# A change to a kernel

A Trainium2 kernel in Tile for eight cores. Each change is traced through the code before it is run; then its result is given, and at the end why.

## The inputs

From the reference program:

~~~python
D_MODEL = 1024
BATCH = 1
SEQ = 1024
DEPTH = 1
D_MIX = D_MODEL
D_A = D_MIX // 2
D_B = D_MIX - D_A
CHUNK = 128
H_A = 4
HD_A = D_A // H_A
H_B = 4
HD_B = D_B // H_B
CONV_W = 31
D_FF = 4 * D_MODEL
IN_COLS = 2 * D_A + 2 * D_B
EPS = 1e-6
DEPTH_2 = 2
N_A_LAYERS = DEPTH_2 // 2
N_B_LAYERS = DEPTH_2 - N_A_LAYERS
QB = 128
DA_HEAD_DIM = 64
DA_HEADS = D_MODEL // (2 * DA_HEAD_DIM)
DA_QK = DA_HEADS * 2 * DA_HEAD_DIM
DA_V = DA_HEADS * 2 * DA_HEAD_DIM
DA_IN = 2 * DA_QK + DA_V + DA_V
LAMBDA_INIT = tuple(0.8 - 0.6 * math.exp(-0.3 * l) for l in range(N_A_LAYERS))
SB_HEAD_DIM = 64
SB_HEADS = D_MODEL // SB_HEAD_DIM
SB_W = SB_HEADS * SB_HEAD_DIM
SB_IN = SB_W + SB_W
ROPE_THETA = 500000.0
ROT_DIM = DA_HEAD_DIM // 4
RMS_EPS = 1e-6
_drawn_inputs = setup_float32
def setup_float32(seed=0):
    out = dict(first_inputs(seed))
    for name, value in second_inputs(seed + 1).items():
        if name != "x":
            out[name + "_2"] = value
    return out
def setup_float32(seed=0):
    import zlib
    import numpy as np
    out = dict(_drawn_inputs(seed))
    spreads = {}
    factors = {'sgu_ln_g': 3.856,
     'sgu_ln_b': 8.0,
     'conv_ln_b': 4.939,
     'a_norm_2': 4.021,
     'a_q_norm_2': 8.0,
     'a_k_norm_2': 8.0,
     'a_lq1_2': 7.542,
     'a_lk1_2': 5.4,
     'a_lk2_2': 4.772,
     'a_subln_2': 6.245,
     'kv_norm_2': 7.005,
     'b_norm_2': 7.102}
    for name, (base, spread) in spreads.items():
        noise = np.random.default_rng([zlib.crc32(name.encode()), seed]).standard_normal(out[name].shape)
        drawn = base * np.exp(spread * noise) if base else spread * noise
        out[name] = __import__('jax').numpy.asarray(drawn.astype(out[name].dtype))
    for name, factor in factors.items():
        out[name] = (out[name] * factor).astype(out[name].dtype)
    return out
def setup_inputs():
    return {k: jnp.asarray(v).astype(jnp.bfloat16) for k, v in setup_float32(0).items()}
~~~

## The kernel

This version passes the check below. Parts that the changes do not touch are left out, as marked.

~~~python
import math
import numpy as np
import concourse.bass as bass
import concourse.tile as tile
from concourse import mybir
from concourse.kernels.custom_comms.mesh import (
    tile_mesh_allgather_device,
    tile_mesh_alltoall_device,
)
F32 = mybir.dt.float32
BF = mybir.dt.bfloat16
FH = mybir.dt.float16
ACT = mybir.ActivationFunctionType
ALU = mybir.AluOpType
AX = mybir.AxisListType
P = 128
EPS = 1e-6
LAMBDA_INIT = 0.8 - 0.6 * math.exp(0.0)
# ... lines 19 to 22 left out
def kernel(tc: tile.TileContext, ins: dict, outs: list) -> None:
# ... lines 24 to 31 left out
    cs_t = nc.inline_tensor(np.ascontiguousarray(cs))
# ... lines 33 to 37 left out
    masks_np = np.concatenate(
# ... lines 39 to 45 left out
        axis=1,
# ... lines 47 to 49 left out
    with ExitStack() as ctx:
        const = ctx.enter_context(tc.sbuf_pool(name="const", bufs=1))
        wp = ctx.enter_context(tc.sbuf_pool(name="wp", bufs=10))
# ... lines 53 to 61 left out
        eye = const.tile([P, P], F32, name="eye")
# ... lines 63 to 65 left out
        def bcast(name, src, n):
            t = const.tile([P, n], BF, name=name)
            nc.sync.dma_start(out=t[:], in_=src.partition_broadcast(P))
            return t
        def wcols(src, c0, n=512, eng=None):
            t = wp.tile([P, 8, n], BF, name="w")
            (eng or nc.sync).dma_start(
                out=t[:], in_=src[:, c0 : c0 + n].rearrange("(k p) c -> p k c", p=P)
            )
            return t
        g1 = bcast("g1", ins["norm1_g"][0], 1024)
        w_in = ins["w_in"][0]
        w_gate = wcols(w_in, 1536)
        w_val = wcols(w_in, 1024)
        rowc = const.tile([1, 1024], BF, name="rowc")
        nc.sync.dma_start(out=rowc[:, 0:512], in_=ins["conv_b"][0:1, :])
        nc.sync.dma_start(out=rowc[:, 512:1024], in_=ins["sgu_b"][0:1].rearrange("o h t -> o (h t)"))
        vec = const.tile([8, P], BF, name="vec")
        nc.sync.dma_start(out=vec[0:4, :], in_=ins["conv_ln_g"][0].rearrange("(a b) -> a b", b=P))
        nc.sync.dma_start(out=vec[4:8, :], in_=ins["conv_ln_b"][0].rearrange("(a b) -> a b", b=P))
        w_v = wcols(w_in, 512)
        sg = bcast("sg", ins["sgu_ln_g"][0], 512)
        sb = bcast("sb", ins["sgu_ln_b"][0], 512)
        sw = const.tile([P, 4, P], BF, name="sw")
        nc.sync.dma_start(out=sw[:], in_=ins["sgu_w"][0].rearrange("h t s -> t h s"))
        masks = const.tile([P, 5 * P], F32, name="masks")
        nc.sync.dma_start(out=masks[:], in_=masks_t[:, :])
        w_u = wcols(w_in, 0)
        w_o = [wcols(ins["w_out"][0], 512 * i) for i in range(2)]
        g2 = bcast("g2", ins["norm2_g"][0], 1024)
        eyeb = const.tile([P, P], BF, name="eyeb")
        nc.vector.tensor_copy(eyeb[:], eye[:])
        eyeh = const.tile([P, P], FH, name="eyeh")
        nc.vector.tensor_copy(eyeh[:], eye[:])
        ones = const.tile([1, P], BF, name="ones")
        nc.vector.memset(ones[:], 1.0)
        mhalf = const.tile([P, 64], F32, name="mhalf")
        nc.vector.memset(mhalf[:], -0.5)
        st = ctx.enter_context(tc.sbuf_pool(name="st", bufs=4))
        def rsqrt(dst, src, scale, n, parts=P):
            t = st.tile([P, n], F32, name="rs_t", tag=f"rs{n}")
            nc.vector.tensor_scalar(t[:parts], src, scale, EPS, op0=ALU.mult, op1=ALU.add)
            nc.gpsimd.tensor_tensor(out=dst, in0=t[:parts], in1=mhalf[:parts, 0:n], op=ALU.pow)
        def rms_rstd(src, scratch, n, parts=P, name="rr"):
            ss = st.tile([P, 1], F32, name="ss", tag="ss")
            nc.scalar.activation(scratch, src, ACT.Square, accum_out=ss[:parts])
            r = st.tile([P, 1], F32, name="rstd", tag="rstd")
            rsqrt(r[:parts], ss[:parts], 1.0 / n, 1, parts)
# ... lines 114 to 122 left out
        with ExitStack() as pa:
            wk = pa.enter_context(tc.sbuf_pool(name="wkA", bufs=1))
            ps = pa.enter_context(tc.psum_pool(name="psA", bufs=1))
            mixh = wk.tile([P, 8, P], BF, name="mixh")
            mixl = wk.tile([P, 8, P], BF, name="mixl")
            mh2 = mixh[:].rearrange("p a b -> p (a b)")
            ml2 = mixl[:].rearrange("p a b -> p (a b)")
            pcw = ps.tile([P, 4, 32], BF, name="pcw", tag="tp", bufs=2)
            for h in range(4):
                nc.tensor.transpose(pcw[:, h, 0:31], cw[:, h * P : (h + 1) * P], eyeb[0:31, 0:31])
            cwT = const.tile([P, 4, 32], F32, name="cwT")
            nc.scalar.activation(cwT[:, :, 0:31], pcw[:, :, 0:31], ACT.Copy, scale=0.5)
# ... lines 135 to 139 left out
            for q in range(2):
                sl = slice(512 * q, 512 * q + 512)
                nc.vector.scalar_tensor_tensor(h1[:, sl], xb[:, sl], r1[:], g1[:, sl], op0=ALU.mult, op1=ALU.mult)
            hh = wk.tile([32, 1024], F32, name="hh", tag="t1024", bufs=2)
            nc.vector.scalar_tensor_tensor(hh[:], xh[:], rh[0:32], g1[0:32, :], op0=ALU.mult, op1=ALU.mult)
            hTh = wk.tile([P, 8, 160], BF, name="hTh")
            hTl = wk.tile([P, 8, 160], BF, name="hTl")
            for q in range(2):
                pt = ps.tile([P, 4, P], F32, name="pt", tag="tp", bufs=2)
                for k in range(4):
                    nc.tensor.transpose(pt[:, k, :], h1[:, (4 * q + k) * P : (4 * q + k + 1) * P], eye[:])
                sl = slice(4 * q, 4 * q + 4)
                nc.scalar.copy(hTh[:, sl, 32:160], pt[:])
                nc.vector.tensor_tensor(hTl[:, sl, 32:160], pt[:], hTh[:, sl, 32:160], op=ALU.subtract)
            pth = ps.tile([P, 8, 32], F32, name="pth", tag="tp", bufs=2)
            for k in range(8):
                nc.tensor.transpose(pth[:, k, :], hh[:, k * P : (k + 1) * P], eye[0:32, 0:32])
            nc.scalar.copy(hTh[:, :, 0:32], pth[:])
            nc.vector.tensor_tensor(hTl[:, :, 0:32], pth[:], hTh[:, :, 0:32], op=ALU.subtract)
            diag = wk.tile([P, 4, 31, P], FH, name="diag")
            for h in range(4):
                for k in range(31):
                    if k % 8 == 7:
                        nc.gpsimd.tensor_scalar(diag[:, h, k, :], eyeh[:], cwT[:, h, k : k + 1], None, op0=ALU.mult)
                    elif k % 3 == 1:
                        nc.scalar.activation(diag[:, h, k, :], eyeh[:], ACT.Copy, scale=cwT[:, h, k : k + 1])
                    else:
                        nc.vector.tensor_scalar(diag[:, h, k, :], eyeh[:], cwT[:, h, k : k + 1], None, op0=ALU.mult)
            gT = wk.tile([P, 4, 160], FH, name="gT")
            for q in range(2):
                pva = ps.tile([P, 2, 160], F32, name="pva", tag="mm", bufs=4)
                pga = ps.tile([P, 2, 160], F32, name="pga", tag="mm", bufs=4)
                for dst, w in ((pga, w_gate), (pva, w_val)):
                    for j in range(2):
                        c = (2 * q + j) * P
                        for k in range(8):
                            nc.tensor.matmul(dst[:, j, :], w[:, k, c : c + P], hTh[:, k, :], start=(k == 0), stop=False)
                            nc.tensor.matmul(dst[:, j, :], w[:, k, c : c + P], hTl[:, k, :], start=False, stop=(k == 7))
                tg = wk.tile([P, 2, 160], F32, name="tg", bufs=2)
                nc.scalar.activation(tg[:], pga[:], ACT.Tanh, scale=0.5)
# ... lines 180 to 185 stand in the diff
                for k in range(31):
                    nc.tensor.matmul(
# ... lines 188 to 193 stand in the diff
                nc.tensor.matmul(pv[:], hTl[:, k, 32:160], w_v[:, k, :], start=False, stop=(k == 7))
            vg = wk.tile([P, 512], F32, name="vg", tag="t512", bufs=4)
            nc.scalar.activation(vg[:], pv[:], ACT.Gelu)
            vst = st.tile([P, 6], F32, name="vst")
            nc.vector.bn_stats(vst[:], vg[:])
            vmv = st.tile([P, 2], F32, name="vmv")
            nc.vector.bn_aggr(vmv[:], vst[:])
            vr = st.tile([P, 1], F32, name="vr")
            rsqrt(vr[:], vmv[:, 1:2], 1.0, 1)
            vn = wk.tile([P, 512], F32, name="vn", tag="t512", bufs=4)
            nc.vector.tensor_scalar(vn[:], vg[:], vmv[:, 0:1], vr[:], op0=ALU.subtract, op1=ALU.mult)
            nc.vector.tensor_tensor(vn[:], vn[:], sg[:], op=ALU.mult)
            nc.vector.tensor_tensor(vn[:], vn[:], sb[:], op=ALU.add)
            vh = wk.tile([P, 512], BF, name="vh")
# ... lines 208 to 253 stand in the diff
                    nc.tensor.matmul(pu[:, j, :], w_u[:, k, j * P : (j + 1) * P], hTh[:, k, 32:160], start=(k == 0), stop=False)
                    nc.tensor.matmul(pu[:, j, :], w_u[:, k, j * P : (j + 1) * P], hTl[:, k, 32:160], start=False, stop=(k == 7))
            uT = wk.tile([P, 512], F32, name="uT")
            nc.scalar.activation(uT[:], pu[:].rearrange("p a b -> p (a b)"), ACT.Gelu)
            pm = ps.tile([P, 512], F32, name="pm", tag="mm", bufs=4)
            nc.tensor.matmul(pm[:], ones[:], rowc[:, 512:1024], start=True, stop=False, skip_group_check=True)
            for h in range(4):
                sl = slice(h * P, (h + 1) * P)
                nc.tensor.matmul(pm[:, sl], vh[:, sl], wT[:, h, :], start=False, stop=False, skip_group_check=True)
                nc.tensor.matmul(pm[:, sl], vl[:, sl], wT[:, h, :], start=False, stop=True, skip_group_check=True)
            av = wk.tile([P, 512], F32, name="av", tag="t512", bufs=4)
            nc.vector.tensor_tensor(av[:], uT[:], pm[:], op=ALU.mult)
            nc.scalar.copy(mh2[:, 0:512], av[:])
            nc.vector.tensor_tensor(ml2[:, 0:512], av[:], mh2[:, 0:512], op=ALU.subtract)
            x1 = keep.tile([P, 1024], F32, name="x1")
            for n in range(2):
                py = ps.tile([P, 512], F32, name="py", tag="y", bufs=2)
                for k in (4, 5, 6, 7, 0, 1, 2, 3):
# ... lines 272 to 305 stand in the diff
                nc.scalar.activation(junk[:, sl], x1[:, sl], ACT.Square, accum_out=s2[:, q : q + 1])
            s2s = st.tile([P, 1], F32, name="s2s")
            nc.vector.tensor_tensor(s2s[:], s2[:, 0:1], s2[:, 1:2], op=ALU.add)
            r2 = st.tile([P, 1], F32, name="r2")
            rsqrt(r2[:], s2s[:], 1.0 / 1024, 1)
            h2 = wk.tile([P, 1024], FH, name="h2")
            h2T = wk.tile([P, 8, P], FH, name="h2T")
            for q in range(2):
                sl = slice(512 * q, 512 * q + 512)
                nc.vector.scalar_tensor_tensor(h2[:, sl], x1[:, sl], r2[:], g2[:, sl], op0=ALU.mult, op1=ALU.mult)
                pt2 = ps.tile([P, 4, P], FH, name="pt2", tag="tp", bufs=2)
# ... lines 317 to 320 left out
                else:
                    nc.scalar.copy(h2T[:, 4 * q : 4 * q + 4, :], pt2[:])
            py0 = ps.tile([P, 512], F32, name="py0", tag="y", bufs=2)
            py1 = ps.tile([P, 512], F32, name="py1", tag="y", bufs=2)
            fT = [None] * 8
            wf2 = [None] * 8
            def ff1(c):
                w1 = wcols(ins["w_ff1"][0], 512 * c)
                w2 = wp.tile([P, 4, 1024], BF, name="w")
                nc.sync.dma_start(
                    out=w2[:], in_=ins["w_ff2"][0][512 * c : 512 * c + 512, :].rearrange("(f p) d -> p f d", p=P)
                )
                wf2[c] = w2
                pf = ps.tile([P, 4, P], F32, name="pf", tag="mm", bufs=4)
                for j in range(4):
                    for k in range(8):
                        nc.tensor.matmul(pf[:, j, :], w1[:, k, j * P : (j + 1) * P], h2T[:, k, :], start=(k == 0), stop=(k == 7))
                rl = wk.tile([P, 512], F32, name="rl", tag="t512", bufs=4)
                pf2 = pf[:].rearrange("p a b -> p (a b)")
                nc.scalar.activation(rl[:], pf2, ACT.Relu, scale=0.125)
                t = wk.tile([P, 4, P], FH, name="fT", bufs=3)
                nc.vector.tensor_tensor(t[:].rearrange("p a b -> p (a b)"), rl[:], rl[:], op=ALU.mult)
                fT[c] = t
            def ff2(c):
                for j, n in [(j, n) for j in range(4) for n in range(2)] if c < 7 else [(j, n) for n in range(2) for j in range(4)]:
                    nc.tensor.matmul(
# ... lines 347 to 359 stand in the diff
                nc.sync.dma_start(
                    out=aw[:, :, j * P : (j + 1) * P],
                    in_=ins["a_w_in_2"][0][:, bass.ds(pid * 128 + j * 1024, 128)].rearrange("(k p) c -> p k c", p=P),
                )
            x2 = wk.tile([P, 1024], F32, name="x2", tag="t1024", bufs=2)
            x3 = keep.tile([P, 1024], F32, name="x3")
            ha = wk.tile([P, 1024], F32, name="ha", tag="t1024", bufs=2)
            s4 = st.tile([P, 2, 2], F32, name="s4")
            for n, py in ((0, py0), (1, py1)):
                sl = slice(n * 512, (n + 1) * 512)
                nc.vector.scalar_tensor_tensor(x2[:, sl], py[:], 64.0, x1[:, sl], op0=ALU.mult, op1=ALU.add)
                nc.scalar.activation(junk[:, sl], x2[:, sl], ACT.Square, accum_out=s4[:, 0, n : n + 1])
                nc.vector.tensor_tensor(x3[:, sl], x2[:, sl], gf[:, sl], op=ALU.mult)
                nc.scalar.activation(junk[:, sl], x3[:, sl], ACT.Square, accum_out=s4[:, 1, n : n + 1])
            for n in range(2):
                sl = slice(n * 512, (n + 1) * 512)
                nc.vector.tensor_tensor(ha[:, sl], x3[:, sl], ga[:, sl], op=ALU.mult)
            s42 = st.tile([P, 2], F32, name="s42")
            nc.vector.tensor_reduce(s42[:], s4[:], axis=AX.X, op=ALU.add)
            m2 = st.tile([P, 2], F32, name="m2")
            nc.vector.tensor_scalar(m2[:, 0:1], s42[:, 0:1], 1.0 / 1024, EPS, op0=ALU.mult, op1=ALU.add)
            em = st.tile([P, 1], F32, name="em")
            nc.vector.tensor_scalar(em[:], m2[:, 0:1], EPS, None, op0=ALU.mult)
            nc.vector.scalar_tensor_tensor(m2[:, 1:2], s42[:, 1:2], 1.0 / 1024, em[:], op0=ALU.mult, op1=ALU.add)
            rr = st.tile([P, 2], F32, name="rr")
            nc.gpsimd.tensor_tensor(out=rr[:], in0=m2[:], in1=mhalf[:, 0:2], op=ALU.pow)
            haT = [keep.tile([P, 8, P], FH, name=f"haT{a}") for a in range(2)]
            for q in range(2):
                sl = slice(q * 512, (q + 1) * 512)
                nc.vector.tensor_scalar(ha[:, sl], ha[:, sl], rr[:, 1:2], None, op0=ALU.mult)
                pt = ps.tile([P, 4, P], F32, name="pt", tag="tp", bufs=2)
                for k in range(4):
                    nc.tensor.transpose(pt[:, k, :], ha[:, (4 * q + k) * P : (4 * q + k + 1) * P], eye[:])
                sl = slice(4 * q, 4 * q + 4)
                nc.scalar.copy(haT[0][:, sl, :], pt[:])
                nc.vector.tensor_tensor(haT[1][:, sl, :], pt[:], haT[0][:, sl, :], op=ALU.subtract)
            nc.scalar.activation(x3[:], x3[:], ACT.Copy, scale=rr[:, 0:1])
        x4 = keep.tile([P, 1024], F32, name="x4")
        with ExitStack() as pb:
            wk = pb.enter_context(tc.sbuf_pool(name="wkB", bufs=1))
            ps1 = ExitStack()
            ps = ps1.enter_context(tc.psum_pool(name="psB", bufs=1))
            hall = [wk.tile([P, 8, 8, P], FH, name=f"hall{a}") for a in range(2)]
            gather2(
# ... lines 404 to 420 stand in the diff
                        first_mm.append(mm)
            def stage_lo(i):
# ... lines 423 to 496 stand in the diff
                nc.vector.reciprocal(lr[:, 0:1], ls[:, 1:2])
# ... lines 498 to 504 stand in the diff
                at, le = ats[i]
                pta = ps.tile([P, 8, P], FH, name="pta", tag="pta", bufs=1)
# ... lines 507 to 513 stand in the diff
                po = ps.tile([P, P], F32, name="po", tag="po", bufs=1)
                for j in range(i + 1):
                    nc.tensor.matmul(po[:], aT[:, j, :], vv[:, j, :], start=(j == 0), stop=(j == i))
                so = wk.tile([P, P], FH, name="so", bufs=2)
                sso = st.tile([P, 1], F32, name="sso")
                nc.scalar.activation(so[:], po[:], ACT.Square, accum_out=sso[:])
                nc.vector.scalar_tensor_tensor(sso[:], sso[:], 1.0 / P, le[:], op0=ALU.mult, op1=ALU.add)
# ... lines 521 to 550 stand in the diff
            stage_b(4)
            for t in range(5, 11):
                if t < 8:
                    stage_b(t)
                if t - 2 in ons and t - 2 > 3:
                    stage_d(t - 2, ons[t - 2])
                if t - 1 < 8:
                    ons[t - 1] = stage_c(t - 1)
            def after(dma):
                tc.add_manual_dep(
                    dma.ins, first_mm[0].ins.name,
# ... lines 562 to 564 left out
            for lst, src in ((w_ao, "a_w_out_2"), (w_bo, "b_w_out_2")):
                for nn in range(2):
                    t = wp.tile([P, 8, 512], BF, name="w")
                    after(nc.sync.dma_start(
                        out=t[:], in_=ins[src][0][:, nn * 512 : nn * 512 + 512].rearrange("(k p) c -> p k c", p=P)))
                    lst.append(t)
            kvw = wp.tile([P, 8, 512], BF, name="w")
            for j in range(2):
                after(nc.sync.dma_start(
                    out=kvw[:, :, j * P : (j + 1) * P],
                    in_=ins["w_kv_2"][:, bass.ds(pid * 128 + j * 1024, 128)].rearrange("(k p) c -> p k c", p=P),
                ))
                after(nc.sync.dma_start(
                    out=kvw[:, :, (2 + j) * P : (3 + j) * P],
                    in_=ins["b_w_in_2"][0][:, bass.ds(pid * 128 + j * 1024, 128)].rearrange("(k p) c -> p k c", p=P),
                ))
            pg = ps.tile([P, 16], BF, name="pg", tag="po", bufs=1)
            nc.tensor.transpose(pg[:], gains2[:], eyeb[0:16, 0:16])
            gT2 = const.tile([P, 16], F32, name="gT2")
            nc.scalar.copy(gT2[:], pg[:])
            kvh = wp.tile([P, 8, 512], FH, name="w")
# ... lines 586 to 588 left out
            oall = wk.tile([P, 8, P], FH, name="oall")
            tile_mesh_alltoall_device(tc, oall[:], oT[:], replica_groups=GROUPS)
            junk = hall[0][:, 0, :, :].rearrange("p k c -> p (k c)")
            s5 = st.tile([P, 2], F32, name="s5")
            for nn in range(2):
                py = ps.tile([P, 512], F32, name="pyB", tag="s", bufs=3)
                for k in range(8):
                    nc.tensor.matmul(py[:], oall[:, k, :], w_ao[nn][:, k, :], start=(k == 0), stop=(k == 7))
                sl = slice(nn * 512, (nn + 1) * 512)
                nc.vector.tensor_tensor(x4[:, sl], py[:], x3[:, sl], op=ALU.add)
                nc.scalar.activation(junk[:, sl], x4[:, sl], ACT.Square, accum_out=s5[:, nn : nn + 1])
            s5s = st.tile([P, 1], F32, name="s5s")
            nc.vector.tensor_tensor(s5s[:], s5[:, 0:1], s5[:, 1:2], op=ALU.add)
            rb = st.tile([P, 1], F32, name="rb")
            rsqrt(rb[:], s5s[:], 1.0 / 1024, 1)
            hb = wk.tile([P, 1024], FH, name="hb", tag="oall")
            hbT = [keep.tile([P, 4, P], FH, name=f"hbT{q}") for q in range(2)]
            for q in range(2):
                sl = slice(q * 512, (q + 1) * 512)
                nc.vector.tensor_scalar(hb[:, sl], x4[:, sl], rb[:], None, op0=ALU.mult)
                pt2 = ps.tile([P, 4, P], FH, name="pt2b", tag="pta" if q else "po", bufs=1)
                for k in range(4):
                    nc.tensor.transpose(pt2[:, k, :], hb[:, (4 * q + k) * P : (4 * q + k + 1) * P], eyeh[:])
                nc.scalar.copy(hbT[q][:], pt2[:])
        with ExitStack() as pcx:
            wk = pcx.enter_context(tc.sbuf_pool(name="wkC", bufs=1))
            ps = pcx.enter_context(tc.psum_pool(name="psC", bufs=1))
            hall = [wp.tile([P, 8, 4, P], FH, name="w") for q in range(2)]
# ... lines 617 to 620 left out
            kT = wk.tile([P, 1024], FH, name="kT")
            qz = wk.tile([P, 2, 1024], FH, name="qz")
            nc.vector.memset(qz[:], 0.0)
            vz = wk.tile([P, 8, 2, P], FH, name="vz")
            nc.vector.memset(vz[:], 0.0)
            sgT = wk.tile([P, 1024], FH, name="sgT")
# ... lines 627 to 629 left out
            def part(key, q):
                c0, c = key
                if q == 0:
                    pjs[key] = ps.tile([P, 512], F32, name="pj", tag="pz", bufs=8)
                for k in range(4):
                    nc.tensor.matmul(
                        pjs[key][:], kvh[:, 4 * q + k, c0 : c0 + P], hall[q][:, 4 * c : 4 * c + 4, k, :],
# ... lines 637 to 639 left out
            def zunit(c, j, h):
                qs, qe = max(c * 512, j * P), (c + 1) * 512
                n = qe - qs
                pz = ps.tile([P, 512], F32, name="pz", tag="pz", bufs=8)
                nc.tensor.matmul(
                    pz[:, 0:n], kT[:, j * P : (j + 1) * P], qz[:, h, qs:qe], start=True, stop=(j < 4 * c), skip_group_check=True
                )
                if j >= 4 * c:
                    nc.tensor.matmul(pz[:, 0:P], eyeb[:], maskb[:, 3 * P : 4 * P], start=False, stop=True, skip_group_check=True)
                lt = wk.tile([P, n], BF, name=f"L{c}{j}{h}")
                bt = wk.tile([P, n], BF, name=f"B{c}{j}{h}")
                t = wk.tile([P, 512], F32, name="spl", bufs=4)
                nc.scalar.activation(t[:, 0:n], pz[:, 0:n], ACT.Softplus)
                nc.vector.tensor_tensor(bt[:], pz[:, 0:n], t[:, 0:n], op=ALU.subtract)
# ... lines 654 to 658 left out
            for c in range(2):
                cs_ = slice(c * 512, (c + 1) * 512)
# ... lines 661 to 687 left out
            for c in range(2):
                tg = wk.tile([P, 512], F32, name="tgC", bufs=1)
# ... lines 690 to 741 left out
            for nn in range(2):
# ... lines 743 to 745 left out
                sl = slice(nn * 512, (nn + 1) * 512)
                nc.vector.tensor_tensor(xo[nn][:], py[:], x4[:, sl], op=ALU.add)
                tile_mesh_allgather_device(tc, fin[nn][:], xo[nn][:], "R p f -> S p R f", replica_groups=GROUPS)
            for nn in range(2):
                sl = slice(nn * 512, (nn + 1) * 512)
                nc.sync.dma_start(out=out[0][:, sl].rearrange("(r p) d -> p r d", p=P), in_=fin[nn][:])
~~~

## The check

Each version is built for the chip and then run in the instruction-level simulator with its race detector on. The run must end, and the outputs must be finite and agree with the reference within bounds. A version can fail by a data race, a semaphore race, a deadlock, NaN or inf, wrong values, a read of memory that it has not written, or a refusal by the build. The simulator fills memory that was never written with NaN and refuses most reads of bytes that still belong to an earlier tile. Tile gives a tile its slot at its first write; tiles of one tag take their slots in the order in which the code first writes them, while other ready work may be reordered; a deadlock over slots is found when the kernel is built.

## Change 1, to the kernel above

~~~diff
--- before.py
+++ after.py
@@ -180,6 +180,10 @@
                 nc.vector.scalar_tensor_tensor(
                     gT[:, 2 * q : 2 * q + 2, :], tg[:], 1.0, pva[:], op0=ALU.add, op1=ALU.mult
                 )
+            pvc = ps.tile([P, 8], BF, name="pvc", tag="tp", bufs=2)
+            nc.tensor.transpose(pvc[:], vec[:], eyeb[0:8, 0:8])
+            vecT = const.tile([P, 8], F32, name="vecT")
+            nc.scalar.activation(vecT[:], pvc[:], ACT.Copy, scale=0.5)
             pc = ps.tile([P, 512], F32, name="pc", tag="mm", bufs=4)
             nc.tensor.matmul(pc[:], ones[:], rowc[:, 0:512], start=True, stop=False, skip_group_check=True)
             for h in range(4):
@@ -188,6 +192,42 @@
                         pc[:, h * P : (h + 1) * P], gT[:, h, k + 2 : k + 130], diag[:, h, k, :],
                         start=False, stop=(k == 30), skip_group_check=True,
                     )
+            cst = st.tile([P, 4, 6], F32, name="cst")
+            cmv = st.tile([P, 4, 2], F32, name="cmv")
+            for h in range(4):
+                nc.vector.bn_stats(cst[:, h, :], pc[:, h * P : (h + 1) * P])
+                nc.vector.bn_aggr(cmv[:, h, :], cst[:, h, :])
+            cr = st.tile([P, 4], F32, name="cr")
+            rsqrt(cr[:], cmv[:, :, 1], 1.0, 4)
+            zc = wk.tile([P, 512], F32, name="zc", tag="t512", bufs=4)
+            for h in range(4):
+                sl = slice(h * P, (h + 1) * P)
+                nc.vector.tensor_scalar(zc[:, sl], pc[:, sl], cmv[:, h, 0:1], cr[:, h : h + 1], op0=ALU.subtract, op1=ALU.mult)
+            pzt = ps.tile([P, 4, P], F32, name="pzt", tag="tp", bufs=2)
+            yb = wk.tile([P, 512], F32, name="yb", tag="t512", bufs=4)
+            for h in range(4):
+                nc.tensor.transpose(pzt[:, h, :], zc[:, h * P : (h + 1) * P], eye[:])
+            for h in range(4):
+                nc.vector.tensor_scalar(
+                    yb[:, h * P : (h + 1) * P], pzt[:, h, :], vecT[:, h : h + 1], vecT[:, 4 + h : 5 + h],
+                    op0=ALU.mult, op1=ALU.add,
+                )
+            tb = wk.tile([P, 512], F32, name="tb", tag="t512", bufs=4)
+            nc.scalar.activation(tb[:], yb[:], ACT.Tanh)
+            ob = wk.tile([P, 512], F32, name="ob", tag="t512", bufs=4)
+            nc.vector.scalar_tensor_tensor(ob[:], tb[:], 1.0, yb[:], op0=ALU.add, op1=ALU.mult)
+            nc.scalar.copy(mh2[:, 512:1024], ob[:])
+            nc.vector.tensor_tensor(ml2[:, 512:1024], ob[:], mh2[:, 512:1024], op=ALU.subtract)
+            ptw = ps.tile([P, 512], BF, name="ptw", tag="tp", bufs=2)
+            wT = const.tile([P, 4, P], BF, name="wT")
+            for h in range(4):
+                nc.tensor.transpose(ptw[:, h * P : (h + 1) * P], sw[:, h, :], eyeb[:])
+            for h in range(4):
+                nc.vector.tensor_tensor(
+                    wT[:, h, :], ptw[:, h * P : (h + 1) * P], masks[:, 4 * P : 5 * P], op=ALU.mult
+                )
+            maskb = const.tile([P, 4 * P], BF, name="maskb")
+            nc.gpsimd.tensor_copy(maskb[:], masks[:, 0 : 4 * P])
             pv = ps.tile([P, 512], F32, name="pv", tag="mm", bufs=4)
             for k in range(8):
                 nc.tensor.matmul(pv[:], hTh[:, k, 32:160], w_v[:, k, :], start=(k == 0), stop=False)
@@ -208,46 +248,6 @@
             vl = wk.tile([P, 512], BF, name="vl")
             nc.scalar.copy(vh[:], vn[:])
             nc.vector.tensor_tensor(vl[:], vn[:], vh[:], op=ALU.subtract)
-            pvc = ps.tile([P, 8], BF, name="pvc", tag="tp", bufs=2)
-            nc.tensor.transpose(pvc[:], vec[:], eyeb[0:8, 0:8])
-            vecT = const.tile([P, 8], F32, name="vecT")
-            nc.scalar.activation(vecT[:], pvc[:], ACT.Copy, scale=0.5)
-            cst = st.tile([P, 4, 6], F32, name="cst")
-            cmv = st.tile([P, 4, 2], F32, name="cmv")
-            for h in range(4):
-                nc.vector.bn_stats(cst[:, h, :], pc[:, h * P : (h + 1) * P])
-                nc.vector.bn_aggr(cmv[:, h, :], cst[:, h, :])
-            cr = st.tile([P, 4], F32, name="cr")
-            rsqrt(cr[:], cmv[:, :, 1], 1.0, 4)
-            zc = wk.tile([P, 512], F32, name="zc", tag="t512", bufs=4)
-            for h in range(4):
-                sl = slice(h * P, (h + 1) * P)
-                nc.vector.tensor_scalar(zc[:, sl], pc[:, sl], cmv[:, h, 0:1], cr[:, h : h + 1], op0=ALU.subtract, op1=ALU.mult)
-            pzt = ps.tile([P, 4, P], F32, name="pzt", tag="tp", bufs=2)
-            yb = wk.tile([P, 512], F32, name="yb", tag="t512", bufs=4)
-            for h in range(4):
-                nc.tensor.transpose(pzt[:, h, :], zc[:, h * P : (h + 1) * P], eye[:])
-            for h in range(4):
-                nc.vector.tensor_scalar(
-                    yb[:, h * P : (h + 1) * P], pzt[:, h, :], vecT[:, h : h + 1], vecT[:, 4 + h : 5 + h],
-                    op0=ALU.mult, op1=ALU.add,
-                )
-            tb = wk.tile([P, 512], F32, name="tb", tag="t512", bufs=4)
-            nc.scalar.activation(tb[:], yb[:], ACT.Tanh)
-            ob = wk.tile([P, 512], F32, name="ob", tag="t512", bufs=4)
-            nc.vector.scalar_tensor_tensor(ob[:], tb[:], 1.0, yb[:], op0=ALU.add, op1=ALU.mult)
-            nc.scalar.copy(mh2[:, 512:1024], ob[:])
-            nc.vector.tensor_tensor(ml2[:, 512:1024], ob[:], mh2[:, 512:1024], op=ALU.subtract)
-            ptw = ps.tile([P, 512], BF, name="ptw", tag="tp", bufs=2)
-            wT = const.tile([P, 4, P], BF, name="wT")
-            for h in range(4):
-                nc.tensor.transpose(ptw[:, h * P : (h + 1) * P], sw[:, h, :], eyeb[:])
-            for h in range(4):
-                nc.vector.tensor_tensor(
-                    wT[:, h, :], ptw[:, h * P : (h + 1) * P], masks[:, 4 * P : 5 * P], op=ALU.mult
-                )
-            maskb = const.tile([P, 4 * P], BF, name="maskb")
-            nc.gpsimd.tensor_copy(maskb[:], masks[:, 0 : 4 * P])
             pu = ps.tile([P, 4, P], F32, name="pu", tag="mm", bufs=4)
             for j in range(4):
                 for k in range(8):
@@ -272,34 +272,6 @@
                     nc.tensor.matmul(py[:], mixh[:, k, :], w_o[n][:, k, :], start=(k == 4), stop=False)
                     nc.tensor.matmul(py[:], mixl[:, k, :], w_o[n][:, k, :], start=False, stop=(k == 3))
                 nc.vector.tensor_tensor(x1[:, n * 512 : (n + 1) * 512], py[:], xb[:, n * 512 : (n + 1) * 512], op=ALU.add)
-            cst_cs = const.tile([P, 8, 32], F32, name="cst_cs")
-            nc.sync.dma_start(out=cst_cs[:].rearrange("p a b -> p (a b)"), in_=cs_t[:, :])
-            qkg_b = const.tile([P, 2, 64], BF, name="qkg_b")
-            nc.sync.dma_start(out=qkg_b[:, 0, :], in_=ins["a_q_norm_2"][0].partition_broadcast(P))
-            nc.sync.dma_start(out=qkg_b[:, 1, :], in_=ins["a_k_norm_2"][0].partition_broadcast(P))
-            subg = bcast("subg", ins["a_subln_2"][0], 128)
-            lamv = const.tile([P, 4, 64], BF, name="lamv")
-            for j, nm in enumerate(("a_lq1_2", "a_lk1_2", "a_lq2_2", "a_lk2_2")):
-                nc.sync.dma_start(out=lamv[:, j, :], in_=ins[nm][0].partition_broadcast(P))
-            gains2 = const.tile([16, P], BF, name="gains2")
-            nc.sync.dma_start(out=gains2[0:8, :], in_=ins["kv_norm_2"][:].rearrange("(a b) -> a b", b=P))
-            nc.sync.dma_start(out=gains2[8:16, :], in_=ins["b_norm_2"][0].rearrange("(a b) -> a b", b=P))
-            lp = const.tile([P, 2, 64], F32, name="lp")
-            lsum = const.tile([P, 2], F32, name="lsum")
-            for j in range(2):
-                nc.vector.tensor_tensor(lp[:, j, :], lamv[:, 2 * j, :], lamv[:, 2 * j + 1, :], op=ALU.mult)
-            nc.vector.tensor_reduce(lsum[:], lp[:], axis=AX.X, op=ALU.add)
-            lexp = const.tile([P, 2], F32, name="lexp")
-            nc.scalar.activation(lexp[:], lsum[:], ACT.Exp)
-            nlam = const.tile([P, 1], F32, name="nlam")
-            nc.vector.tensor_tensor(nlam[:], lexp[:, 1:2], lexp[:, 0:1], op=ALU.subtract)
-            nc.vector.tensor_scalar(nlam[:], nlam[:], -LAMBDA_INIT, None, op0=ALU.add)
-            mneg = const.tile([P, 1], F32, name="mneg")
-            nc.vector.tensor_reduce(mneg[:], lsum[:], axis=AX.X, op=ALU.max)
-            nc.vector.tensor_scalar(mneg[:], mneg[:], 0.0, -1.0, op0=ALU.max, op1=ALU.mult)
-            nc.vector.tensor_scalar(qkg_b[:, 0, :], qkg_b[:, 0, :], 0.125, None, op0=ALU.mult)
-            subh = const.tile([P, P], F32, name="subh")
-            nc.vector.tensor_scalar(subh[:], subg[:], 0.5 * (1.0 - LAMBDA_INIT), None, op0=ALU.mult)
             s2 = st.tile([P, 2], F32, name="s2")
             for q in range(2):
                 sl = slice(512 * q, 512 * q + 512)
@@ -347,13 +319,48 @@
                         (py0, py1)[n][:], fT[c][:, j, :], wf2[c][:, j, n * 512 : (n + 1) * 512],
                         start=(c == 0 and j == 0), stop=(c == 7 and j == 3),
                     )
+            cst_cs = const.tile([P, 8, 32], F32, name="cst_cs")
+            qkg_b = const.tile([P, 2, 64], BF, name="qkg_b")
+            lamv = const.tile([P, 4, 64], BF, name="lamv")
+            gains2 = const.tile([16, P], BF, name="gains2")
+            late = [
+                (cst_cs[:].rearrange("p a b -> p (a b)"), cs_t[:, :]),
+                (qkg_b[:, 0, :], ins["a_q_norm_2"][0].partition_broadcast(P)),
+                (qkg_b[:, 1, :], ins["a_k_norm_2"][0].partition_broadcast(P)),
+            ] + [
+                (lamv[:, j, :], ins[nm][0].partition_broadcast(P))
+                for j, nm in enumerate(("a_lq1_2", "a_lk1_2", "a_lq2_2", "a_lk2_2"))
+            ] + [
+                (gains2[0:8, :], ins["kv_norm_2"][:].rearrange("(a b) -> a b", b=P)),
+                (gains2[8:16, :], ins["b_norm_2"][0].rearrange("(a b) -> a b", b=P)),
+            ]
             ff1(0)
             for c in range(1, 8):
                 ff1(c)
                 ff2(c - 1)
+                for dst_, src_ in late[2 * c - 2 : 2 * c]:
+                    nc.sync.dma_start(out=dst_, in_=src_)
+                if c == 6:
+                    subg = bcast("subg", ins["a_subln_2"][0], 128)
                 if c == 5:
                     gf = bcast("gf", ins["final_g"][:], 1024)
                     ga = bcast("ga", ins["a_norm_2"][0], 1024)
+            lp = const.tile([P, 2, 64], F32, name="lp")
+            lsum = const.tile([P, 2], F32, name="lsum")
+            for j in range(2):
+                nc.vector.tensor_tensor(lp[:, j, :], lamv[:, 2 * j, :], lamv[:, 2 * j + 1, :], op=ALU.mult)
+            nc.vector.tensor_reduce(lsum[:], lp[:], axis=AX.X, op=ALU.add)
+            lexp = const.tile([P, 2], F32, name="lexp")
+            nc.scalar.activation(lexp[:], lsum[:], ACT.Exp)
+            nlam = const.tile([P, 1], F32, name="nlam")
+            nc.vector.tensor_tensor(nlam[:], lexp[:, 1:2], lexp[:, 0:1], op=ALU.subtract)
+            nc.vector.tensor_scalar(nlam[:], nlam[:], -LAMBDA_INIT, None, op0=ALU.add)
+            mneg = const.tile([P, 1], F32, name="mneg")
+            nc.vector.tensor_reduce(mneg[:], lsum[:], axis=AX.X, op=ALU.max)
+            nc.vector.tensor_scalar(mneg[:], mneg[:], 0.0, -1.0, op0=ALU.max, op1=ALU.mult)
+            nc.vector.tensor_scalar(qkg_b[:, 0, :], qkg_b[:, 0, :], 0.125, None, op0=ALU.mult)
+            subh = const.tile([P, P], F32, name="subh")
+            nc.vector.tensor_scalar(subh[:], subg[:], 0.5 * (1.0 - LAMBDA_INIT), None, op0=ALU.mult)
             ff2(7)
             aw = wp.tile([P, 8, 512], BF, name="w")
             for j in range(4):
@@ -404,17 +411,15 @@
                 [hall[a][:].rearrange("p r k c -> p r (k c)") for a in range(2)],
                 [haT[a][:].rearrange("p k c -> p (k c)") for a in range(2)],
             )
-            kk = wp.tile([P, 4, 1024], BF, name="w")
-            kkT, klT = kk[:, 0:2, :], kk[:, 2:4, :]
-            nc.vector.memset(klT[64:128, 0, :], 0.0)
-            nc.vector.memset(klT[0:64, 1, :], 0.0)
+            qkT = [wp.tile([P, 4, 6, P], BF, name="w") for _ in range(2)]
+            pks, ons = {}, {}
             vv = wk.tile([P, 8, P], FH, name="vv")
             oT = wk.tile([P, 8, P], FH, name="oT")
             first_mm = []
-            qqTs, sgls, ats = {}, {}, {}
+            sgls, ats = {}, {}
             pps = {}
             def stage_hi(i):
-                pps[i] = ps.tile([P, 512], F32, name="pp", tag="s" if i == 2 else "pp", bufs=3 if i == 2 else 2)
+                pps[i] = ps.tile([P, 512], F32, name="pp", tag="pp", bufs=3)
                 for k in range(8):
                     mm = nc.tensor.matmul(pps[i][:], hall[0][:, i, k, :], aw[:, k, :], start=(k == 0), stop=False, skip_group_check=True)
                     if not first_mm:
@@ -423,74 +428,69 @@
                 pp = pps[i]
                 for k in range(8):
                     nc.tensor.matmul(pp[:, 0:256], hall[1][:, i, k, :], aw[:, k, 0:256], start=False, stop=(k == 7), skip_group_check=True)
-                pq = wk.tile([P, 512], F32, name="pq", bufs=2)
-                nc.scalar.copy(pq[:], pp[:])
-                sq = wk.tile([P, 256], F32, name="sq", bufs=1)
-                nc.scalar.activation(sq[:], pq[:, 0:256], ACT.Square)
-                ssq = st.tile([P, 4], F32, name="ssq")
-                nc.vector.tensor_reduce(ssq[:], sq[:].rearrange("p (a b) -> p a b", b=64), axis=AX.X, op=ALU.add)
-                rq = st.tile([P, 4], F32, name="rq")
-                rsqrt(rq[:], ssq[:], 1.0 / 64, 4)
-                qn = wk.tile([P, 4, 64], F32, name="qn", bufs=3)
-                for a in range(4):
-                    nc.vector.scalar_tensor_tensor(
-                        qn[:, a, :], pq[:, a * 64 : (a + 1) * 64], rq[:, a : a + 1], qkg_b[:, a // 2, :],
-                        op0=ALU.mult, op1=ALU.mult,
-                    )
-                rt = wk.tile([P, 4, 32], F32, name="rt", bufs=2)
-                csb = cst_cs[:, i : i + 1, 0:16].to_broadcast([P, 4, 16])
-                nc.gpsimd.tensor_tensor(out=rt[:, :, 0:16], in0=qn[:, :, 0:16], in1=csb, op=ALU.mult)
+            def stage_n(i):
+                pq = wk.tile([P, 2, 512], F32, name="pq", bufs=2)
+                for b in range(2):
+                    nc.scalar.copy(pq[:, b, :], pps[i + b][:])
+                qn = wk.tile([P, 2, 4, 64], F32, name="qn", bufs=2)
+                nc.scalar.activation(qn[:].rearrange("p r a b -> p r (a b)"), pq[:, :, 0:256], ACT.Square)
+                ssq = st.tile([P, 2, 4], F32, name="ssq")
+                nc.vector.tensor_reduce(ssq[:], qn[:], axis=AX.X, op=ALU.add)
+                rq = st.tile([P, 2, 4], F32, name="rq")
+                rsqrt(rq[:].rearrange("p a b -> p (a b)"), ssq[:].rearrange("p a b -> p (a b)"), 1.0 / 64, 8)
+                pqv = pq[:, :, 0:256].rearrange("p r (a b) -> p r a b", b=64)
+                for b in range(2):
+                    nc.vector.tensor_tensor(qn[:, b], pqv[:, b], rq[:, b, :].unsqueeze(2).to_broadcast([P, 4, 64]), op=ALU.mult)
+                    nc.vector.tensor_tensor(
+                        qn[:, b].rearrange("p (t c) b -> p t c b", c=2), qn[:, b].rearrange("p (t c) b -> p t c b", c=2),
+                        qkg_b[:].unsqueeze(2).to_broadcast([P, 2, 2, 64]), op=ALU.mult)
+                rt = wk.tile([P, 2, 4, 32], F32, name="rt", bufs=1)
+                def csb(c0, n):
+                    return cst_cs[:, i : i + 2, c0 : c0 + n].unsqueeze(2).to_broadcast([P, 2, 4, n])
+                nc.gpsimd.tensor_tensor(out=rt[:, :, :, 0:16], in0=qn[:, :, :, 0:16], in1=csb(0, 16), op=ALU.mult)
+                nc.gpsimd.tensor_tensor(out=rt[:, :, :, 16:24], in0=qn[:, :, :, 8:16], in1=csb(16, 8), op=ALU.mult)
+                nc.gpsimd.tensor_tensor(out=rt[:, :, :, 24:32], in0=qn[:, :, :, 0:8], in1=csb(24, 8), op=ALU.mult)
+                nc.gpsimd.tensor_tensor(out=qn[:, :, :, 0:16], in0=rt[:, :, :, 0:16], in1=rt[:, :, :, 16:32], op=ALU.add)
+                pk = wk.tile([P, 2, 6, 2, 64], BF, name="pk", bufs=2)
+                nc.scalar.copy(pk[:, :, 0:2, 0, :], qn[:, :, 0:2, :])
+                nc.vector.tensor_tensor(pk[:, :, 0:2, 1, :], qn[:, :, 0:2, :], pk[:, :, 0:2, 0, :], op=ALU.subtract)
+                for b in range(2):
+                    kd = qn[:, b, 2:4, :].unsqueeze(2).to_broadcast([P, 2, 2, 64])
+                    nc.scalar.copy(pk[:, b, 2:4, :, :], kd)
+                    nc.vector.tensor_tensor(pk[:, b, 4:6, :, :], kd, pk[:, b, 2:4, :, :], op=ALU.subtract)
+                nc.scalar.copy(vv[:, i : i + 2, :], pq[:, :, 256:384])
+                tg = wk.tile([P, 2, P], F32, name="tgB", bufs=1)
+                nc.scalar.activation(tg[:], pq[:, :, 384:512], ACT.Tanh, scale=0.5)
+                sgl = wk.tile([P, 2, P], F32, name="sgl", bufs=4)
                 nc.gpsimd.tensor_tensor(
-                    out=rt[:, :, 16:24], in0=qn[:, :, 8:16],
-                    in1=cst_cs[:, i : i + 1, 16:24].to_broadcast([P, 4, 8]), op=ALU.mult)
-                nc.gpsimd.tensor_tensor(
-                    out=rt[:, :, 24:32], in0=qn[:, :, 0:8],
-                    in1=cst_cs[:, i : i + 1, 24:32].to_broadcast([P, 4, 8]), op=ALU.mult)
-                nc.gpsimd.tensor_tensor(out=qn[:, :, 0:16], in0=rt[:, :, 0:16], in1=rt[:, :, 16:32], op=ALU.add)
-                pk = wk.tile([P, 10, 64], BF, name="pk", bufs=3)
-                nc.scalar.copy(pk[:, 0:4:3, :], qn[:, 0:2, :])
-                nc.scalar.copy(pk[:, 4:8:2, :], qn[:, 2:4, :])
-                nc.gpsimd.tensor_copy(pk[:, 5:8:2, :], qn[:, 2:4, :])
-                nc.vector.tensor_tensor(pk[:, 1:3, :], qn[:, 0:2, :], pk[:, 0:4:3, :], op=ALU.subtract)
-                nc.vector.tensor_tensor(pk[:, 8:10, :], qn[:, 2:4, :], pk[:, 4:8:2, :], op=ALU.subtract)
-                nc.scalar.copy(vv[:, i, :], pq[:, 256:384])
-                tg = wk.tile([P, P], F32, name="tgB", bufs=2)
-                nc.scalar.activation(tg[:], pq[:, 384:512], ACT.Tanh, scale=0.5)
-                sgl = wk.tile([P, P], F32, name="sgl", bufs=8)
-                nc.gpsimd.tensor_tensor(out=sgl[:], in0=pq[:, 384:512], in1=subh[:], op=ALU.mult)
+                    out=sgl[:], in0=pq[:, :, 384:512], in1=subh[:].unsqueeze(1).to_broadcast([P, 2, P]), op=ALU.mult)
                 nc.vector.scalar_tensor_tensor(sgl[:], tg[:], 1.0, sgl[:], op0=ALU.add, op1=ALU.mult)
-                sgls[i] = sgl
-                return pk
-            def stage_t(i, pk):
-                ptq = ps.tile([P, 5, P], BF, name="ptq", tag="ptq", bufs=1)
-                for a in range(5):
-                    nc.tensor.transpose(ptq[:, a, :], pk[:, 2 * a : 2 * a + 2, :].rearrange("p a b -> p (a b)"), eyeb[:])
-                qqT = wk.tile([P, 2, P], BF, name="qqT", bufs=8)
-                ksl = slice(i * P, (i + 1) * P)
-                nc.scalar.copy(qqT[:], ptq[:, 0:2, :])
-                nc.vector.tensor_copy(kkT[:, :, ksl], ptq[:, 2:4, :])
-                nc.scalar.copy(klT[0:64, 0, ksl], ptq[0:64, 4, :])
-                nc.scalar.copy(klT[64:128, 1, ksl], ptq[64:128, 4, :])
-                qqTs[i] = qqT
+                for b in range(2):
+                    sgls[i + b] = sgl[:, b, :]
+                    pks[i + b] = pk[:, b]
+            def stage_t(i):
+                ptq = ps.tile([P, 6, P], BF, name="ptq", tag="ptq", bufs=1)
+                for a in range(6):
+                    nc.tensor.transpose(ptq[:, a, :], pks[i][:, a].rearrange("p a b -> p (a b)"), eyeb[:])
+                nc.scalar.copy(qkT[i // 4][:, i % 4], ptq[:])
             def stage_b(i):
-                qqT = qqTs[i]
                 n = (i + 1) * P
                 pr = []
                 ls = st.tile([P, 2], F32, name="ls")
                 for c in range(2):
-                    s = ps.tile([P, 512 if i < 4 else 1024], F32, name="s", tag="s", bufs=3)
+                    s = ps.tile([P, 512 if i < 4 else 1024], F32, name="s", tag="s", bufs=2 if i < 4 else 3)
                     for b0 in range(0, n, 512):
                         b1 = min(n, b0 + 512)
                         last = b1 == n
-                        nc.tensor.matmul(s[:, b0:b1], qqT[:, c, :], kkT[:, c, b0:b1], start=True, stop=False, skip_group_check=True)
-                        nc.tensor.matmul(s[:, b0:b1], qqT[:, c, :], klT[:, c, b0:b1], start=False, stop=not last, skip_group_check=True)
+                        nc.tensor.matmul(s[:, b0:b1], qkT[i // 4][:, i % 4, c, :], qkT[b0 // 512][:, 0 : (b1 - b0) // P, 2 + c, :], start=True, stop=False, skip_group_check=True)
+                        nc.tensor.matmul(s[:, b0:b1], qkT[i // 4][:, i % 4, c, :], qkT[b0 // 512][:, 0 : (b1 - b0) // P, 4 + c, :], start=False, stop=not last, skip_group_check=True)
                         if last:
                             nc.tensor.matmul(s[:, n - P : n], eyeb[:], maskb[:, 0:P], start=False, stop=True, skip_group_check=True)
                     mx = st.tile([P, 1], F32, name="mx")
                     nc.vector.tensor_reduce(mx[:], s[:, 0:n], axis=AX.X, op=ALU.max, negate=True)
                     if c == 0:
                         nc.vector.tensor_tensor(mx[:], mx[:], mneg[:], op=ALU.add)
-                    pe = wk.tile([P, 1024], FH, name="pe", bufs=4)
+                    pe = wk.tile([P, 1024], FH, name="pe", bufs=5)
                     nc.scalar.activation(pe[:, 0:n], s[:, 0:n], ACT.Exp, bias=mx[:], accum_out=ls[:, c : c + 1])
                     pr.append(pe)
                 lr = st.tile([P, 2], F32, name="lr")
@@ -498,7 +498,7 @@
                 nc.vector.scalar_tensor_tensor(lr[:, 0:1], lr[:, 0:1], ls[:, 0:1], nlam[:], op0=ALU.mult, op1=ALU.mult)
                 le = st.tile([P, 1], F32, name="le", bufs=6)
                 nc.vector.scalar_tensor_tensor(le[:], ls[:, 0:1], EPS, ls[:, 0:1], op0=ALU.mult, op1=ALU.mult)
-                at = wk.tile([P, 1024], FH, name="at", bufs=2)
+                at = pr[1]
                 nc.vector.scalar_tensor_tensor(at[:, 0:n], pr[1][:, 0:n], lr[:, 0:1], pr[0][:, 0:n], op0=ALU.mult, op1=ALU.add)
                 ats[i] = (at, le)
             def stage_c(i):
@@ -507,7 +507,7 @@
                 for j in range(i + 1):
                     nc.tensor.transpose(pta[:, j, :], at[:, j * P : (j + 1) * P], eyeh[:])
                 aT = wk.tile([P, 8, P], FH, name="aT", bufs=2)
-                if i % 2:
+                if i > 3 or i % 2:
                     nc.scalar.copy(aT[:, 0 : i + 1, :], pta[:, 0 : i + 1, :])
                 else:
                     nc.vector.tensor_copy(aT[:, 0 : i + 1, :], pta[:, 0 : i + 1, :])
@@ -521,30 +521,39 @@
                 ros = st.tile([P, 1], F32, name="ros")
                 nc.gpsimd.tensor_tensor(out=ros[:], in0=sso[:], in1=mhalf[:, 0:1], op=ALU.pow)
                 on = wk.tile([P, P], FH, name="on", bufs=2)
-                nc.vector.scalar_tensor_tensor(on[:], po[:], ros[:], sgls[i][:], op0=ALU.mult, op1=ALU.mult)
+                nc.vector.scalar_tensor_tensor(on[:], po[:], ros[:], sgls[i], op0=ALU.mult, op1=ALU.mult)
                 return on
             def stage_d(i, on):
                 pot = ps.tile([P, P], FH, name="pot", tag="po", bufs=1)
                 nc.tensor.transpose(pot[:], on[:], eyeh[:])
                 nc.scalar.copy(oT[:, i, :], pot[:])
-            pks, ons = {}, {}
             for i in range(3):
                 stage_hi(i)
-            for i in range(3):
-                pks[i] = stage_lo(i)
-            stage_t(0, pks[0])
-            for t in range(3, 8):
-                stage_hi(t)
-                pks[t] = stage_lo(t)
-                stage_t(t - 2, pks[t - 2])
-                if t < 7:
-                    stage_b(t - 3)
-                if t >= 5:
-                    stage_d(t - 5, ons[t - 5])
-                if t >= 4:
-                    ons[t - 4] = stage_c(t - 4)
-            stage_t(6, pks[6])
-            stage_t(7, pks[7])
+            for i in range(2):
+                stage_lo(i)
+            stage_n(0)
+            for i in (2, 4, 6):
+                if i > 2:
+                    stage_hi(i)
+                stage_lo(i)
+                stage_hi(i + 1)
+                stage_lo(i + 1)
+                stage_n(i)
+                stage_t(i - 2)
+                if i > 2:
+                    stage_b(i - 3)
+                stage_t(i - 1)
+                if i == 6:
+                    stage_d(0, ons[0])
+                    stage_d(1, ons[1])
+                if i > 2:
+                    ons[i - 4] = stage_c(i - 4)
+                    ons[i - 3] = stage_c(i - 3)
+                if i < 6:
+                    stage_b(i - 2)
+            stage_t(6)
+            stage_t(7)
+            stage_d(2, ons[2])
             stage_d(3, ons[3])
             ps1.close()
             ps = pb.enter_context(tc.psum_pool(name="psB2", bufs=1))
~~~

### Trace

1. Hunks in order.
   - Hunks 1 to 3 (lines 180 to 253): the conv post-processing (`pvc`, `zc`, `pzt`, `yb`, `tb`, `ob`, `ptw`, `wT`, `maskb`) moves from after `vl` to around the conv matmuls, before `pv`. Tags `tp`, `mm`, `t512`.
   - Hunk 4: constant DMAs and the lambda arithmetic leave the `x1` region.
   - Hunk 5: those DMAs return, all but `subg`'s in list `late`, issued inside the feed-forward loop; the arithmetic follows it.
   - Hunk 6: `kk` (one `wp` slot) becomes two `qkT` tiles. `pp` goes to 3 buffers.
   - Hunk 7: `stage_lo` splits off `stage_n`, which treats two blocks at once. `stage_t` makes six transposes. `stage_b` uses `qkT`; `s` has 2 buffers for i < 4, `pe` 5.
   - Hunk 8: `at = pr[1]`.
   - Hunks 9 and 10: copy engine choice, `sgls[i]` as an access pattern, and a new stage schedule.

2. Does moving the conv block starve a tag? `t512` order is now `zc, yb, tb, ob, vg, vn, av, rl`, with 4 buffers. `vg` takes `zc`'s slot, free after the `pzt` transposes. `vn` takes `yb`'s, free after `ob`; `av` takes `tb`'s. None of those readers depends on `vg` or `vn`. In `mm` the order is `pga, pva, pga, pva, pc, pv, pu, pm`; `pc` takes the first `pga`'s slot, read by the tanh before it. In `tp`, `pvc, pzt, ptw` follow one another with readers just behind. No cycle.

3. Are the moved block's inputs written? `vec`, `sw`, `masks` and `eyeb` are loaded or copied above it. `vecT` is written before `yb` reads it; `wT` is complete before `pm`; `mh2[:, 512:1024]` is filled before `py` reads k = 4. Closed.

4. Does `late` cover every constant? It has 1 + 2 + 4 + 2 = 9 entries. `late[2 * c - 2 : 2 * c]` gives 0,1 at c = 1; 2,3 at c = 2; 4,5; 6,7; and entry 8 alone at c = 5. c = 6 and 7 give empty slices. `subg` is loaded at c = 6. `lp`, `nlam`, `mneg`, the `qkg_b` scaling and `subh` come after the loop. `gains2` is read only at `pg`. All are written before read.

5. Can `wp` (10 slots) lock? Six weights, then 16 feed-forward tiles, make 22; `aw` is 23, `qkT` 24 and 25, the four output weights 26 to 29, `kvw` 30, `kvh` 31, `hall` 32 and 33. From `aw` to `kvh` is 9 live tiles. `hall` then reuses slots of finished tiles. `qkT[1]` is first written in `stage_t(4)`, before the `after(...)` loads in code. Its slot frees by the time the feed-forward ends, so it waits for nothing later. A `qkT` tile is 4·6·128·2 = 6144 bytes, within the 8192-byte slot.

6. PSUM banks in `psB`: `pp` 3, `s` 2, `ptq` 1 (6·128·2 = 1536 bytes), `pta` 1, `po` 1: 8. In `psB2`: `s` 1024 fp32 is two banks × 3 = 6, plus `pta` and `po`: 8. The Trainium skill's PSUM page gives 8 banks of 2 KiB, so both fit exactly.

7. Do `pp` slots turn over? `stage_hi(0..2)` fills three. `stage_lo(0)`, `stage_lo(1)`, `stage_n(0)` copies both out. Then `stage_lo(2)`, `stage_hi(3)` into block 0's slot, `stage_n(2)`. At i = 4, `stage_hi(4)` and `stage_hi(5)` use slots of 1 and 2, copied out by `stage_n(0)` and `stage_n(2)`. At i = 6 blocks 6 and 7 use those of 3 and 4; 4 was read by `stage_n(4)`. No wait points forward.

8. Shapes in `stage_n`. `pq[:, :, 0:256]` is [P,2,256], and `qn` viewed `p r (a b)` matches. The reduce gives [P,2,4]. `rsqrt` with n = 8 reads `mhalf[:, 0:8]` of 64. `rq[:, b, :].unsqueeze(2)` broadcasts to [P,4,64]. `qkg_b` broadcast to [P,2,2,64] puts t = 0 on the q heads and t = 1 on the k heads, as `a // 2` did. `csb` gives [P,2,4,n] from rows i and i+1. Every operand has at most three free dimensions, and no GpSimd operand is in PSUM: `pq`, `qn`, `rt`, `subh`, `cst_cs` and `sgl` are SBUF.

9. Is rotary intact? `rt[..., 16:24]` takes `qn[8:16]`, `rt[..., 24:32]` takes `qn[0:8]`, and only then is `qn[0:16]` overwritten by the sum. Same arithmetic as before, paired.

10. Does the split score agree? `pk` chunk c is [q_hi, q_lo]; chunk 2+c is [k_hi, k_hi]; chunk 4+c is [k_lo, k_lo]. After transposing, the first matmul gives (q_hi + q_lo)·k_hi and the second (q_hi + q_lo)·k_lo. The old `klT` held zeros against q_lo; the new form only adds the small q_lo·k_lo term. All six chunks of `pk` are written, so no unwritten byte reaches `ptq`, and the vanished memsets are not needed.

11. Indexing in `stage_b`. i = 0: n = 128, `qkT[0][:, 0:1, 2 + c, :]`. i = 3: four blocks, 512 columns. i = 5: n = 768, b0 = 0 takes four blocks of `qkT[0]`, b0 = 512 takes `qkT[1][:, 0:2]`, from `stage_t(4)` and `(5)`. i = 7 takes all eight. The moving operand is [P,nb,128], as `hall[q][:, 4 * c : 4 * c + 4, k, :]` is in `part`. Each 512-column half of a two-bank `s` is one bank with its own `start=True`.

12. Schedule by hand.
   - i = 2: t(0), t(1), b(0).
   - i = 4: t(2), b(1), t(3), c(0), c(1), b(2).
   - i = 6: t(4), b(3), t(5), d(0), d(1), c(2), c(3).
   - Then t(6), t(7), d(2), d(3); b(4); b(5), c(4); b(6), d(4), c(5); b(7), d(5), c(6); d(6), c(7); d(7).

   Each b(i) follows t(0..i), each c follows its b, each d its c. `on` has 2 buffers: 0 and 1 are consumed by d(0), d(1) before c(2) allocates.

13. Rotations. `pk` has 2 buffers: `stage_n(4)` reuses pair 0 after t(0), t(1); `stage_n(6)` reuses pair 2 after t(2), t(3). `sgl` has 4 buffers for 4 pairs. `pe` has 5: at b(1), `at` of block 0 plus two new ones is 3 live; at b(5), `at` of 4 plus two is 3. Tag `po` serves both `po` and `pot`, each read before the next is written.

14. Is `at = pr[1]` unsafe in place? Input 0 and output are the same elements. The Trainium skill's Vector page warns of partial overlap when a single-source op uses the 2-port mode; this op has two tensor inputs and exact overlap. The sum for `ls` came from the Exp's accumulator earlier. Safe.

15. SBUF growth in `wkB`. Removed: `pq` 4096, `sq` 1024, `qn` 3072, `rt` 1024, `pk` 3840, `tgB` 1024, `sgl` 4096, `qqT` 4096, `at` 4096 = 26368. Added: 8192 + 4096 + 1024 + 6144 + 1024 + 4096 + 2048 (`pe`) = 26624. Growth is 256 bytes, plus 128 in `st` (`rs8`). The total needs lines left out, so it cannot be formed.

16. Weighing. No fault emerged. The riskiest new access is the two-tile key read in `stage_b`, closed by `qkT[b0 // 512][:, 0 : (b1 - b0) // P, 2 + c, :]` against `nc.scalar.copy(qkT[i // 4][:, i % 4], ptq[:])` for every earlier block. The remaining exposure is the unseen SBUF total and acceptance of the broadcast patterns by the build. The forecast is a pass.

Verdict before the run: it passes the check (chance of passing: 84 in 100).

### Result

The version passed the check.

## Why change 1 passed

A near version deadlocked:

~~~text
concourse.bass_interp.DeadlockException: Deadlock detected!
Tile on_1796 (needed by I-1797, InstTensorScalarPtr from kernel.py::524) is waiting for a slot of tag 'on' (without tag= or offset=, a tile's tag is its name) of pool 'wkB' (bufs=2); all of that tag's slots are held by on_1631, on_1647.
Tile po_1805 (needed by I-1806, InstMatmult from kernel.py::516) is waiting for a slot of tag 'po' (without tag= or offset=, a tile's tag is its name) of pool 'psB' (bufs=1); all of that tag's slots are held by po_1786.
If the tiles on a line above must be live at the same time, raise bufs= for their tag or give some of them another tag.
[cut]
~~~

From that version to this one:

~~~diff
--- before.py
+++ after.py
@@ -544,4 +544,7 @@
                     stage_b(i - 3)
                 stage_t(i - 1)
+                if i == 6:
+                    stage_d(0, ons[0])
+                    stage_d(1, ons[1])
                 if i > 2:
                     ons[i - 4] = stage_c(i - 4)
@@ -549,7 +552,4 @@
                 if i < 6:
                     stage_b(i - 2)
-                else:
-                    stage_d(0, ons[0])
-                    stage_d(1, ons[1])
             stage_t(6)
             stage_t(7)
~~~

The place most likely to break is the two-slot tag `on` in the new pairwise schedule. `stage_c` writes `on = wk.tile([P, P], FH, name="on", bufs=2)`, and only the transpose in `stage_d` releases it.

At i == 4, `ons[i - 4]` and `ons[i - 3]` create blocks 0 and 1, filling both slots. At i == 6 the same two lines create blocks 2 and 3. The passing code runs `stage_d(0, ons[0])` and `stage_d(1, ons[1])` before them.

The near version kept those two calls in the `else:` arm, after both `stage_c` calls. Tiles of one tag take slots in code order. So `on_1796`, wanted by the `scalar_tensor_tensor` of `stage_c(2)`, waited while `on_1631` and `on_1647`, likely blocks 0 and 1, held both slots.

`po` has one slot, held by `po_1786`, likely block 2's. Its last reader is the instruction that writes `on_1796`. Block 3's `po_1805` waits behind it, and so would the `pot` tiles of the late `stage_d` calls, which share tag `po`. Those transposes are what would free `on`, so the cycle closes.

The rule comes from the message and from the stated slot rule. Later, d(2) and d(3) precede c(4), and each further d precedes the c that needs its slot.

On a chip. No chip run of this version is shown, and a pass in the simulator leaves that open.

The trace in hindsight. The forecast was right. Step 12 decided it: `on` "has 2 buffers: 0 and 1 are consumed by d(0), d(1) before c(2) allocates".

Step 13 holds for `pe`: "at b(1), `at` of block 0 plus two new ones is 3 live". Its own order, "b(0)" then "b(1)", "c(0)", "c(1)", "b(2)", gives that count, and the same step leaves out an equal one: at b(3), c(2) has not run, so block 2's `at` plus two is also 3. The count stands.

Step 15's total rested on left-out lines; step 16 named `qkT` as the riskiest access instead of `on`. The pass settles the open doubts on SBUF space and the broadcast patterns for the build.

To carry over. When a schedule runs a producer stage twice per trip, check that the consumers releasing a two-slot tag stand in the code before the next pair of producers, above all where consumer and producer also share a one-slot PSUM tag.
